# A change to a kernel

A Trainium2 kernel in raw Bass. Each change is traced through the code before it is run; then its result is given, and at the end why.

## The inputs

From the reference program:

~~~python
D_MODEL = 1024
BATCH = 1
SEQ = 512
DEPTH = 2
GRID_W = 64
CTX_LEN = 256
N_EVEN = (DEPTH + 1) // 2
N_ODD = DEPTH // 2
RMS_EPS = 1e-6
POOL_WIDTH = D_MODEL // 2
POOL_WINDOWS = (2, 4, 8, 16)
POOL_GROUP = POOL_WIDTH // len(POOL_WINDOWS)
HG_WIDTH = D_MODEL // 2
HG_HEAD_DIM = 128
HG_HEADS = HG_WIDTH // HG_HEAD_DIM
HG_CHUNK = 64
AB_IN = POOL_WIDTH + 5 * HG_WIDTH
AB_MIX = POOL_WIDTH + HG_WIDTH
ATT_HEAD_DIM = 128
ATT_HEADS = D_MODEL // ATT_HEAD_DIM
ATT_KV_HEADS = 2
ATT_GROUP = ATT_HEADS // ATT_KV_HEADS
ATT_IN = (ATT_HEADS + 2 * ATT_KV_HEADS) * ATT_HEAD_DIM
Q_BLOCK = 128
ROPE_THETA = 10000.0
FFN_HIDDEN = ((8 * D_MODEL + 3 * 256 - 1) // (3 * 256)) * 256
F32 = jnp.float32
N_A_LAYERS = DEPTH // 2
N_B_LAYERS = DEPTH - N_A_LAYERS
GATED_NORM_EPS = 1e-5
SSM_EXPAND = 2
SSM_D_INNER = SSM_EXPAND * D_MODEL
SSM_HEAD_DIM = 64
SSM_N_HEADS = SSM_D_INNER // SSM_HEAD_DIM
SSM_N_GROUPS = 8
SSM_D_STATE = 128
SSM_CONV = 4
SSM_CHUNK = 128
FFN_DIM = 2816
def setup_inputs(seed=0):
    out = dict(first_inputs(seed))
    for name, value in second_inputs(seed + 1).items():
        if name != "x":
            out[name + "_2"] = value
    return out
def setup_inputs(seed=0):
    import zlib
    import numpy as np
    out = dict(_drawn_inputs(seed))
    spreads = {}
    factors = {'norm_g': 2.796,
     'hg_lower': 8.0,
     'hg_onorm_g': 8.0,
     'att_qnorm_g': 8.0,
     'att_knorm_g': 8.0,
     'a_norm_2': 4.427,
     'ssm_conv_b_2': 4.906,
     'ssm_d_2': 200.0,
     'ssm_norm_2': 6.759,
     'kv_norm_2': 8.0,
     'b_norm_2': 8.0,
     'ffn_norm_2': 6.104}
    for name, (base, spread) in spreads.items():
        noise = np.random.default_rng([zlib.crc32(name.encode()), seed]).standard_normal(out[name].shape)
        drawn = base * np.exp(spread * noise) if base else spread * noise
        out[name] = __import__('jax').numpy.asarray(drawn.astype(out[name].dtype))
    for name, factor in factors.items():
        out[name] = (out[name] * factor).astype(out[name].dtype)
    return out
~~~

## The kernel

This version passes the check below. Parts that the changes do not touch are left out, as marked.

~~~python
import numpy as np
import concourse.bass as bass
from concourse import mybir
from contextlib import ExitStack
P = 128
D = 1024
ND = D // P
TL, TC = 512, 256
TA = TL + TC
HID = 2816
NH = HID // P
EPS = 1e-6
GEPS = 1e-5
RAW, SPL = 4, 2
KC = 11
NBANK = 4
CH = 128
NCH = TA // CH
HEADS = 4
LEVELS = (1, 2, 4, 8, 16, 32, 64)
DI = 2048
NG = 8
NSH = 32
SCALE = float(P) ** -0.5
# ... lines 25 to 42 left out
def upto(taken, n, seed=0):
    return taken[0], taken[1] + n + seed
# ... lines 45 to 47 left out
    def take(self, name, n):
        if name not in self.sems:
            self.sems[name], self.at[name] = self.make(name), 0
        base = self.at[name]
        self.at[name] += n
        return self.sems[name], base
def build(nc, xT, ctxT, cvec, vecs, cst, ada0n, ada0, ada1, w_ab_in, w_ab_out, w_pool, w_f0u, w_f0d, w_att_in, w_att_out,
# ... lines 55 to 58 left out
    with ctx:
# ... lines 60 to 69 left out
        K = 1024
# ... lines 71 to 82 left out
        ones = seq("ones", [P, P])
        ident = seq("ident", [P, P])
# ... lines 85 to 94 left out
        ps = [two[i // 2][:, 512 * (i % 2):512 * (i % 2) + 512] for i in range(8)]
# ... lines 96 to 101 left out
        def arena(name, shape, off, dt=f32):
            t = at(name, shape, A0 + off, dt)
            assert made[name][1] <= A0 + ARENA, name
            return t
# ... lines 106 to 115 left out
        cnt = Counts(lambda n: ctx.enter_context(nc.semaphore(n)))
# ... lines 117 to 120 left out
        mm_free = cnt.take("mm_free", 0)[0]
# ... lines 122 to 148 left out
            def dve(self, dve): pass
            def pe(self, pe): pass
# ... lines 151 to 156 left out
        third = (arena("third_hi", [P, 8, P], 132 * K, f32r), arena("third_lo", [P, 8, P], 136 * K, f32r))
# ... lines 158 to 161 left out
        class Side:
            def sp(self, sp, i, j): pass
            def act_first(self, act): pass
            def dve_first(self, dve): pass
# ... lines 166 to 176 stand in the diff
                self.side, self.gate_ctx, self.early, self.free_k = side or Side(), gate_ctx, early, free_k
                self.spl = 2 * SPL if hi_act else SPL
# ... lines 179 to 198 left out
            def sp(self, sp):
                def turn(i, a):
                    for j in range(RAW):
# ... lines 202 to 204 left out
                        sp.dma_start(w_raw[j][:, 0:self.kt], src).then_inc(raw_ready[j], 16)
# ... lines 206 to 245 left out
            def pe(self, pe):
# ... lines 247 to 281 left out
                def turn(i, a):
# ... lines 283 to 290 left out
                    for n in range(SPL if head else 0, self.per):
                        bank = self.bank(n)
                        pe.wait_ge(mm_free, self.tile0 + self.per * i + n + 1 + NBANK - self.per)
                        if isinstance(i, int) and i == 0 and n == 0 and self.first_after:
                            pe.wait_ge(mm_free, self.tile0 + 1 + NBANK - self.per + self.first_after)
                        both = self.ctx_rhs is not None and self.per * a + n >= self.ctx_from
                        first_tile = self.early is not None and not head and isinstance(i, int) and i == 0 and n == 0
                        for part in range(self.parts):
                            j = n * self.parts + part
                            s = j % self.spl
                            w_h, w_l = self.split(i, j)
# ... lines 302 to 309 stand in the diff
                                    if first_tile:
                                        pe.wait_ge(*self.early.tile_ready(k))
                                    nc.tensor.matmul(dst, w_h[:, k], hi, start=kk == 0, stop=False)
                                    nc.tensor.matmul(dst, w_h[:, k], lo, start=False, stop=False)
                                    last = nc.tensor.matmul(dst, w_l[:, k], hi, start=False,
                                                            stop=kk == self.parts * self.kt - 1)
                                    if self.free_k and isinstance(i, int) and self.per * i + n == self.tiles - 1 and k < self.kt - 1:
# ... lines 317 to 322 stand in the diff
            def act(self, act):
# ... lines 324 to 328 left out
            def round_hi(self, act, i, j):
# ... lines 330 to 332 left out
                nc.scalar.copy(s_hi[j % self.spl][:, 0:self.kt], w_raw[j][:, 0:self.kt]).then_inc(hi_done, 1)
# ... lines 334 to 337 left out
            def dve(self, dve):
                self.side.dve_first(dve)
                if self.evac_dve:
                    self.loops(dve, lambda i, a: self.evac_dve(self, dve, i, a))
                elif self.rows:
                    self.loops(dve, lambda i, a: self.rows.dve(dve, i, a))
            def tile(self, i, n):
                return SPL + self.chunk0 + RAW * i + (n + 1) * self.parts
            def bank(self, n):
                return n % NBANK if self.per == NBANK else n % 2
# ... lines 348 to 353 stand in the diff
                return (mm_free, NBANK + self.tile0 + self.tiles)
        class OutGemm(Phase):
            def __init__(self, w, parts, kt, rhs, tail, gate=None, k_gate=None, bank_gate=None, banks=(4, 5, 7, 0), t=TL,
                         ctx_rhs=None, ctx_banks=(), side=None, hi_act=False, bank_gate_at=3, led=0, after=None, third=None, third_free=None):
# ... lines 358 to 369 left out
            def place(self, c):
                g, r = divmod(c, 4 * self.parts)
                part, t = divmod(r, 4)
# ... lines 373 to 380 left out
            def ctx_out(self, t):
                return ps[self.ctx_banks[t % len(self.ctx_banks)]][:, 0:TC]
# ... lines 383 to 480 left out
            def dve(self, dve):
                for t in range(ND):
                    self.tail.dve(self, dve, t)
                    self.side.dve(dve, t, 0)
                self.tail.dve_end(dve)
# ... lines 486 to 500 left out
            def dve(self, dve, t):
                j = t - 1
                if 1 <= j:
                    dve.wait_ge(*upto(self.sq_ready, j + 1))
                    so_far = self.buf(0) if self.so_far is None else self.so_far
                    sig(nc.vector, nc.vector.tensor_tensor(self.buf(0) if j == ND - 2 else so_far, so_far, self.buf(j), ALU.add), self.sq_added)
            def pe(self, pe, t):
                out_ = ps[self.bank][:, 0:self.n]
                if t == ND - 2:
                    pe.wait_ge(*upto(self.sq_added, ND - 2))
                    nc.tensor.matmul(out_, ones[:], self.buf(0), start=True, stop=False)
                if t == ND - 1:
                    pe.wait_ge(*upto(self.sq_ready, ND))
                    nc.tensor.matmul(out_, ones[:], self.buf(t), start=False, stop=True).then_inc(self.sq_summed[0], 1)
# ... lines 515 to 519 left out
            def dve(self, g, dve, t):
                self.sum.dve(dve, t)
                dve.wait_ge(*g.tile_done(t))
                nc.vector.tensor_tensor(x[:, t], x[:, t], g.out(t), ALU.add).then_inc(mm_free, 1)
# ... lines 524 to 528 left out
            def pe(self, pe, t):
                self.sum.pe(pe, t)
# ... lines 531 to 564 left out
            def pe(self, pe, t):
                if t < ND - 1:
                    self.sum.pe(pe, t)
# ... lines 568 to 649 left out
            def pe(self, pe, t):
                self.sum.pe(pe, t)
# ... lines 652 to 756 left out
            def dve(self, g, dve, t):
                if t == ND - 1:
                    self.csum.dve(dve, t)
                super().dve(g, dve, t)
                if t < ND - 1:
                    self.csum.dve(dve, t)
            def pe(self, pe, t):
                self.sum.pe(pe, t)
                if t < ND - 1:
                    self.csum.pe(pe, t)
# ... lines 767 to 781 left out
            def dve(self, g, dve, t):
                self.sum.dve(dve, t)
            def pe(self, pe, t):
                self.sum.pe(pe, t)
# ... lines 786 to 812 left out
            def pe(self, pe):
                for k in range(self.nt):
                    pe.wait_ge(self.sq_ready[0], self.sq_ready[1] + k + 1)
                    nc.tensor.matmul(ps[6][:, 0:self.t], ones[:], self.bufs[k % 2][:, 0:self.t], start=k == 0,
                                     stop=k == self.nt - 1).then_inc(self.sq_summed[0], 1)
# ... lines 818 to 854 left out
            def ready(self, k):
                return (self.added[0], self.added[1] + k + 1)
# ... lines 857 to 890 left out
            def dve(self, dve):
                dve.wait_ge(*upto(self.c_ready, 1))
# ... lines 893 to 912 left out
            def dve(self, dve, i, a, part=0, parts=1):
                if a < self.until:
                    for q in range(part * self.per // parts, (part + 1) * self.per // parts):
                        self.rows.chunk(dve, self.first + self.per * i + q, (self.rows.m0 + self.first) // 2 + (self.per // 2) * i + q // 2, q % 2)
# ... lines 917 to 998 left out
            def pe(self, pe, t, q):
                if t == 1:
                    pe.wait_ge(*upto(self.sq, 1))
                    for k in range(ND):
                        last = nc.tensor.matmul(ps[1][:, 0:TC], ones[:], ch_sq[:, k], start=k == 0, stop=k == ND - 1)
                    last.then_inc(self.sum[0], 1)
# ... lines 1005 to 1066 left out
            def pe(self, pe, i, n):
                if (i, n) == (7, 1):
                    pe.wait_ge(*upto(self.folded, ND))
                    nc.tensor.matmul(ps[6][:], ones[:], self.acc, start=True, stop=True).then_inc(self.sum[0], 1)
# ... lines 1071 to 1107 left out
            def pe(self, pe, i, n):
                if (i, n) == (0, 2):
                    pe.wait_ge(*upto(self.sq, 1))
                    for k in range(ND):
                        last = nc.tensor.matmul(ps[6][:, 0:TC], ones[:], ch_sq[:, k], start=k == 0, stop=k == ND - 1)
                    last.then_inc(self.sum[0], 1)
# ... lines 1114 to 1212 left out
        f_ready = cnt.take("hg_f", 2 * HEADS)
        def z_evac_act(g, act, i, a):
            funcs = {0: [ACT.Copy] * 4, 1: [ACT.Silu] * 4}.get(a, [ACT.Silu, ACT.Sigmoid, ACT.Sigmoid, ACT.Copy])
            if a == 4:
                act.wait_ge(ada_used, 4 + 2 * 32)
# ... lines 1218 to 1223 stand in the diff
                nc.scalar.activation(dst[:, CTX], g.ctx_out(n), funcs[n]).then_inc(mm_free, 1)
                if a >= 2 and n >= 2:
# ... lines 1226 to 1228 left out
                    act.wait_ge(mm_free, NBANK + g.tile0 + 4 * i + n)
                    nc.scalar.activation(f, f, ACT.Identity, scale=omlv[:, d:d + 1], bias=lbv[:, d:d + 1]).then_inc(f_ready[0], 1)
# ... lines 1231 to 1244 left out
            def dve(self, dve):
                sig(nc.vector, nc.vector.tensor_tensor(small[:, 24:32], V("hg_lower", 0, 8), V("hg_lower", 8, 8), ALU.subtract), self.diff)
                dve.wait_ge(self.lb[0], self.lb[1] + 1)
                vstep(nc.vector.tensor_scalar(omlv, lbv, -1.0, 1.0, ALU.mult, ALU.add))
# ... lines 1249 to 1251 left out
        class Windows:
# ... lines 1253 to 1255 left out
            def dve(self, g, dve, turn):
                if turn == 0:
                    dve.wait_ge(phase_in, self.edges)
                    dve.wait_ge(mm_free, NBANK + g.tile0 + 4)
# ... lines 1260 to 1262 left out
                for w in (2 * turn, 2 * turn + 1):
                    u, half = z[:, w], 1 << w
                    nc.vector.tensor_copy(p_buf[2][:, 8:8 + TC], u[:, CTX])
                    vstep(nc.vector.tensor_copy(p_buf[2][:, 16 + TC:16 + TC + TL], u[:, LAT]))
                    src = 2
                    for j in range(w + 1):
                        step, dst = 1 << j, j % 2
                        n = PW - 2 * step + 1
                        vstep(nc.vector.tensor_tensor(p_buf[dst][:, 0:n], p_buf[src][:, 0:n], p_buf[src][:, step:step + n], ALU.add))
                        src = dst
                    s_ctx, s_lat = p_buf[src][:, 8 - half:8 - half + TC], p_buf[src][:, 16 + TC - half:16 + TC - half + TL]
                    for e, v in enumerate((s_ctx[:, 0:8], s_ctx[:, TC - 8:TC], s_lat[:, 0:8], s_lat[:, TL - 8:TL])):
                        last = nc.vector.tensor_tensor(v, v, p_edge[:, w, 8 * e:8 * e + 8], ALU.mult)
# ... lines 1276 to 1294 stand in the diff
                self.gate, self.windows, self.val = gate, windows, loaded(1)
# ... lines 1296 to 1302 stand in the diff
                self.rstd, self.o_read, self.gated = cnt.take("hg_rstd", n), cnt.take("hg_o_read", n), cnt.take("hg_gated", n)
# ... lines 1304 to 1307 left out
                for h in range(n + 1):
                    t = h - 1
# ... lines 1310 to 1315 stand in the diff
                    if t >= 0:
# ... lines 1317 to 1346 left out
            def chunks(self, *use):
                return self.slot(*use)[:, 0:TA].rearrange("p (c t) -> p c t", c=NCH)
            def ready(self, *use):
                return upto(self.in_ps, self.signalled.index(use) + 1)
            def freed(self, what, h, i=0):
# ... lines 1352 to 1365 left out
                return upto(self.pool_lo, self.pool_at.index(h) + 1)
# ... lines 1367 to 1406 stand in the diff
                def tail_kv(t, d):
# ... lines 1408 to 1411 left out
                    last.then_inc(self.in_ps[0], 1)
                def tail_o(t, part):
                    if part == 0:
                        open_slot("o", t)
                        pe.wait_ge(*upto(self.masked, 5 * t + 5))
                        pe.wait_ge(*upto(self.blocks, 2 * t + 2))
# ... lines 1418 to 1424 left out
                    if part:
                        last.then_inc(self.o_ready[0], 1)
                def tail_pool(g):
# ... lines 1428 to 1430 left out
                    pe.wait_ge(*upto(self.windows.ready, 4))
                    nc.tensor.matmul(dst[:, 0:512], p_w[:, g], z[:, g, 0:512], start=True, stop=True)
                    nc.tensor.matmul(dst[:, 512:TA], p_w[:, g], z[:, g, 512:TA], start=True, stop=True).then_inc(self.in_ps[0], 1)
                def tail_sum(t):
                    open_slot("sum", t)
                    dst, sq = self.slot("sum", t), z[:, 10 + 4 * t]
# ... lines 1437 to 1457 stand in the diff
                    else:
# ... lines 1459 to 1485 left out
                pe.wait_ge(*self.freed("sum", HEADS - 1))
            def keys(self, act, h):
                for d in range(2):
                    if h >= 2:
# ... lines 1490 to 1505 stand in the diff
                nc.scalar.preload_act_table_set(LN_EXP)
# ... lines 1507 to 1512 stand in the diff
                            if t >= 1:
# ... lines 1514 to 1523 stand in the diff
                    if h + 1 < HEADS:
                        self.keys(act, h + 1)
# ... lines 1526 to 1571 stand in the diff
                    nc.vector.tensor_tensor(ho, ho, z[:, 4 + t], ALU.mult).then_inc(self.gated[0], 1)
                def rest(t):
                    dve.wait_ge(*upto(self.mix_hi, t + 1))
                    nc.vector.tensor_tensor(mix_lo[4 + t][:], z[:, 11 + 4 * t], mix_hi[4 + t][:].bitcast(f32), ALU.subtract).then_inc(self.mix_lo[0], 1)
                def mask(h, l):
                    dve.wait_ge(*self.ready("level", h, l))
                    dve.wait_ge(*(upto(self.masked, 5 * h + l) if l else upto(self.diag, h + 1)))
                    m = hmask[:, l:l + 1].bitcast(mybir.dt.uint32).to_broadcast([P, NCH, P])
                    nc.vector.copy_predicated(hg_a[h % 2][:, :, :], m, self.chunks("level", h, l)).then_inc(self.masked[0], 1)
                def pool_lo(g):
                    dve.wait_ge(*upto(self.pool_hi, self.pool_at.index(g) + 1))
                    nc.vector.scalar_tensor_tensor(mix_lo[g][:], self.slot("pool", g)[:, 0:TA], V("pool_scale", g),
                                                   mix_hi[g][:].bitcast(f32), ALU.mult, ALU.subtract).then_inc(self.pool_lo[0], 1)
                def chain(t):
                    for d in range(2):
                        dve.wait_ge(*self.ready("kv", t, d))
                    dve.wait_ge(*upto(self.tree, 7 * t + 7))
                    if t >= 1:
                        dve.wait_ge(*upto(self.o_ready, t))
                    for i in range(NCH - 1):
                        for d in range(2):
# ... lines 1593 to 1596 left out
                            else:
                                last = nc.vector.tensor_copy(h_st[d][0][:], kv)
# ... lines 1599 to 1613 stand in the diff
                            rest(t - 1)
                        step(h, 1)
# ... lines 1616 to 1629 left out
                        step(h, 5)
                    if t >= 0:
# ... lines 1632 to 1640 stand in the diff
                rest(HEADS - 1)
            def prod(self, h, l, flat=False):
                n = TA >> l
                v = hg_t[:, :, TA - 2 * n:TA - n] if l else z[:, 9 + 4 * h:11 + 4 * h]
                return v if flat else v.rearrange("p d (n s) -> p d n s", s=2)
        def y_evac(dst, cdst=None):
            def act(g, act, i, a):
                for n in range(g.per):
# ... lines 1649 to 1654 left out
                    ins.then_inc(mm_free, 1)
# ... lines 1656 to 1756 left out
            def dve(self, dve):
                n = len(self.side.heads)
                self.heads(dve, 2, n - 1)
                self.q_rest(dve, 0)
                self.k_rest(dve, 0)
                self.scale(dve, n - 1)
# ... lines 1763 to 1866 left out
            def dve(self, dve, i, n):
                if (i, n) != (2, 3):
                    return
                for k in range(ND):
                    dve.wait_ge(*upto(self.hi, k + 1))
                    nc.vector.tensor_tensor(h_lo[:, k], ps[4 + k % 2][:], h_hi[:, k].bitcast(f32), ALU.subtract).then_inc(self.lo[0], 1)
# ... lines 1873 to 1880 left out
            def pe(self, pe):
                if not self.inside:
                    self.turn(pe)
# ... lines 1884 to 2005 left out
                        nc.vector.tensor_tensor(self.heads[h]["lo"], ps[6 + h % 2][:], self.heads[h]["hi"].bitcast(f32), ALU.subtract).then_inc(self.lo[0], 1)
# ... lines 2007 to 2822 left out
            def pe(self, pe):
                pe.sem_inc(chunk_done, SPL)
                pe.wait_ge(dve_step, 1)
                pe.wait_ge(const_in, 32)
# ... lines 2827 to 2830 left out
            def dve(self, dve):
                dve.wait_ge(*self.rms.done)
                for k in range(ND):
                    sig(nc.vector, nc.vector.scalar_tensor_tensor(y[:, k], x[:, k], V("final_norm", k), rstd[:], ALU.mult, ALU.mult), self.scaled)
# ... lines 2835 to 2857 left out
        AdaC(ada_bufs0, None)
# ... lines 2859 to 2866 stand in the diff
        gm = OutGemm(w_ab_out, 1, 8, lambda k: (mix_hi[k][:, LAT], mix_lo[k][:, LAT]), tail, ctx_rhs=lambda k: (mix_hi[k][:, CTX], mix_lo[k][:, CTX]),
                     k_gate=lambda k: upto(hg.pool_lo, 4) if k < 4 else upto(hg.mix_lo, k - 3), banks=(0, 1, 4), ctx_banks=(2, 3, 5), led=2, third=third, third_free=upto(hg.o_ready, HEADS - 1))
        hg.product = gm
# ... lines 2870 to 2872 left out
        def ffn_add(up, down, ap, evac, tail, early=None, first_after=0):
            g = Gemm(up, 2 * NH, 1, 8, hrhs, evac_act=evac.act, evac_dve=evac.dve, gate_k=ap and ap.tile_ready, table=ACT.Silu, early=early,
                     own=(third, fourth, fifth) if ap else (), own_after=ap and ap.total_begun, first_after=first_after)
# ... lines 2876 to 2879 left out
        gu = Gemm(w_f0u, 2 * NH, 1, 8, hrhs, evac_act=sw.act, evac_dve=sw.dve, gate_k=tail.tile_ready, table=ACT.Silu, side=rows1, peel=tuple(range(1, 11)),
                  own=(third, fourth0, fifth), own_after=tail.total_begun)
# ... lines 2882 to 2912 left out
        at_ = at1 = Attention([dict(q=(q_hi[h], z1_lo[:, h, 0:TL]), k=(k_hi[h // 4], z1_lo[:, 8 + h // 4]),
                              values=[v1[:, (h // 4) * 6 + c] for c in range(6)],
                              hi=o1_hi[h][:], lo=o1_lo[h][:]) for h in range(8)], rp, tk)
# ... lines 2916 to 2928 left out
        def conv_ffn(layer, up, down, before, r, first_after=0):
# ... lines 2930 to 2940 left out
        at_ = tk.attention = Dilated(gm, tk, ng.last_read)
        r = AddGainTail(vgain("ffn_norm", 8))
        gm = product(r, OutGemm(w_o, 1, 8, lambda k: (o2_hi[k][:], o2_lo[k][:]), r, k_gate=lambda k: upto(at_.lo, k + 1), banks=(0, 4, 5, 7), led=2))
        at_.out = gm
# ... lines 2945 to 2947 left out
        block = ctx.enter_context(nc.Block())
# ... lines 2949 to 3009 left out
    def chunks(w, kt, order=None):
        k, f = w.shape
        v = w.reshape(k // (kt * P), kt, P, f // P, P).transpose(3, 0, 2, 1, 4)
        if order is not None:
            v = v[order]
        return np.ascontiguousarray(v.reshape(-1, P, kt, P))
# ... lines 3016 to 3070 left out
~~~

## The check

Each version is built for the chip and then run in the instruction-level simulator with its race detector on. The run must end, and the outputs must be finite and agree with the reference within bounds. A version can fail by a data race, a semaphore race, a deadlock, NaN or inf, wrong values, a read of memory that it has not written, or a refusal by the build. The simulator fills memory that was never written with NaN and refuses most reads of bytes that still belong to an earlier tile.

## Change 1, to the kernel above

~~~diff
--- before.py
+++ after.py
@@ -166,11 +166,13 @@
             def act(self, act, i, q): pass
             def dve(self, dve, i, q): pass
             def pe(self, pe, i, n): pass
+            def pe_between(self, pe, i, n, part, k): pass
         class Gemm(Phase):
             def __init__(self, w, tiles, parts, kt, rhs, t=TL, ctx_rhs=None, ctx_from=0, evac_act=None, evac_dve=None,
                          peel=(), gate=None, gate_k=None, gate_c=None, rows=None, table=None, hi_act=False, side=None, gate_ctx=None,
-                         early=None, free_k=None, third=None, first_after=0, own=(), own_after=None):
+                         early=None, free_k=None, third=None, first_after=0, own=(), own_after=None, ctx_pairs=False):
                 super().__init__()
+                self.ctx_pairs = ctx_pairs
                 self.own, self.own_after = own, own_after
                 self.third, self.first_after, self.quad = third, first_after, len(own) == RAW - SPL + 1
                 self.seam_peel = tuple(sorted({1, 2, *peel})) if self.quad else None
@@ -302,8 +304,10 @@
                             pe.wait_ge(split_done, RAW + self.chunk0 + RAW * i + j + 1)
                             if both and self.gate_ctx:
                                 pe.wait_ge(*self.gate_ctx)
-                            for rhs, dst in ((self.rhs, ps[bank][:, 0:self.t]),) + (
-                                    ((self.ctx_rhs, self.ctx_out(n)),) if both else ()):
+                            for half, (rhs, dst) in enumerate(((self.rhs, ps[bank][:, 0:self.t]),) + (
+                                    ((self.ctx_rhs, self.ctx_out(n)),) if both else ())):
+                                if half and self.ctx_pairs:
+                                    pe.wait_ge(mm_free, self.tile0 + self.per * i + n - 1 + NBANK)
                                 for k in range(self.kt):
                                     kk = part * self.kt + k
                                     hi, lo = rhs(kk)
@@ -317,6 +321,8 @@
                                         last.then_inc(self.free_k, 1)
                                     if first_tile and k == 3:
                                         self.early.sum_last(pe)
+                                    if k < self.kt - 1:
+                                        self.side.pe_between(pe, i, n, half, k)
                             last.then_inc(chunk_done, 1)
                         self.side.pe(pe, i, n)
                 self.loops(pe, turn, self.seam_peel if self.quad else self.pe_peel)
@@ -348,6 +354,8 @@
             def out(self, n):
                 return ps[self.bank(n)][:, 0:self.t]
             def ctx_out(self, n):
+                if self.ctx_pairs:
+                    return ps[4 + n % 2][:, TC * (n // 2):TC * (n // 2) + TC]
                 return ps[4 + n][:, 0:TC]
             @property
             def all_read(self):
@@ -1218,6 +1226,8 @@
             if a == 4:
                 hg.keys(act, 0)
             for n in range(4):
+                if a == 5:
+                    hg.first_head(act, n)
                 act.wait_ge(chunk_done, g.tile(i, n))
                 dst = z[:, 4 * i + n]
                 nc.scalar.activation(dst[:, LAT], g.out(n), funcs[n])
@@ -1276,19 +1286,32 @@
                     vstep(last)
                     nc.vector.scalar_tensor_tensor(u[:, CTX], s_ctx, 0.5 / half, u[:, CTX], ALU.mult, ALU.subtract)
                     sig(nc.vector, nc.vector.scalar_tensor_tensor(u[:, LAT], s_lat, 0.5 / half, u[:, LAT], ALU.mult, ALU.subtract), self.ready)
-        hg_q = [[arena(f"hg_q{b}{d}", [P, TA], (6 * b + 3 * d if b else 132 + 3 * d) * K) for d in range(2)] for b in range(2)]
-        hg_k = [[arena(f"hg_k{b}{d}", [P, TA], (12 + 6 * b + 3 * d if b else 138 + 3 * d) * K) for d in range(2)] for b in range(2)]
-        hg_t = arena("hg_t", [P, 2, TA], 24 * K)
-        hg_a = [arena(f"hg_a{b}", [P, NCH, P], (30 + 3 * b) * K) for b in range(2)]
+        hg_qq = [arena(f"hg_qq{b}", [P, 2, TA], (6 if b else 132) * K) for b in range(2)]
+        hg_kk = [arena(f"hg_kk{b}", [P, 2, TA], (18 if b else 138) * K) for b in range(2)]
+        hg_q = [[hg_qq[b][:, 1 - d] for d in range(2)] for b in range(2)]
+        hg_k = [[hg_kk[b][:, d] for d in range(2)] for b in range(2)]
+        hg_kc = [arena(f"hg_kc{i}", [P, TA], 3 * i * K) for i in range(2)]
+        hg_t = arena("hg_t", [P, 2, TA], 120 * K)
+        hg_a = [arena(f"hg_a{b}", [P, NCH, P], 33 * K if b else 126 * K + 512) for b in range(2)]
         v_tok = [arena(f"v_tok{b}", [P, NCH, P], (36 + 3 * b) * K) for b in range(2)]
         k_tok = [arena(f"k_tok{d}", [P, NCH, P], (42 + 3 * d) * K) for d in range(2)]
-        h_st = [[arena(f"h_st{d}{i}", [P, P], 120 * K + 512 * (5 * d + i)) for i in range(NCH - 1)] for d in range(2)]
-        p_w = arena("p_w", [P, 4, P], 125 * K)
+        h_st = [[arena(f"h_st{d}{i}", [P, P], 12 * K + 512 * (5 * d + i)) for i in range(NCH - 1)] for d in range(2)]
+        p_w = arena("p_w", [P, 4, P], 30 * K)
         t_end = lambda b, d: small[:, 32 + 12 * b + 6 * d:38 + 12 * b + 6 * d]
         t_ends = lambda b: small[:, 32 + 12 * b:44 + 12 * b].rearrange("p (d c) -> p d c", d=2)
         mix_hi = [arena(f"mix_hi{k}", [P, TA], (48 + 3 * (k if k < 4 else 8 + 4 * (k - 4))) * K, f32r) for k in range(8)]
         mix_lo = [arena(f"mix_lo{k}", [P, TA], (48 + 3 * (4 + k if k < 3 else 10 if k == 3 else 9 + 4 * (k - 4))) * K, f32r) for k in range(8)]
         TAIL_POOL = {2: (0,), 3: (1,), 4: (2, 3)}
+        def both(v, half, n):
+            return bass.AP(v.tensor, v.offset, [list(v.ap[0]), [2 * half, n // (2 * half)], [TA + half, 2], [1, half]])
+        class FirstHead(Side):
+            def pe(self, pe, i, n):
+                if isinstance(i, int) and (i, n) == (5, 0):
+                    hg.diagonal(pe, 0)
+            def pe_between(self, pe, i, n, part, k):
+                at_ = ((1, 0, 6), (1, 1, 5), (2, 0, 2), (2, 0, 6), (2, 1, 4), (3, 0, 1), (3, 0, 6))
+                if isinstance(i, int) and i == 5 and (n, part, k) in at_:
+                    hg.level(pe, 0, at_.index((n, part, k)))
         class Hgrn(Phase):
             def __init__(self, gate, windows):
                 super().__init__()
@@ -1296,7 +1319,8 @@
                 n = HEADS
                 self.k_ready, self.q_ready = cnt.take("hg_k_ready", 2 * n), cnt.take("hg_q_ready", 2 * n)
                 self.tree = cnt.take("hg_tree", 7 * n)
-                self.stepped, self.half_in = cnt.take("hg_stepped", 14 * n), cnt.take("hg_half_read", 7 * n)
+                self.q_stepped, self.k_stepped = cnt.take("hg_stepped", 7 * n), cnt.take("hg_half_read", 7 * n)
+                self.kc = cnt.take("hg_kc", 7 * n)
                 self.diag, self.masked, self.blocks = cnt.take("hg_diag", n), cnt.take("hg_masked", 5 * n), cnt.take("hg_blocks", 2 * n)
                 self.v_read, self.k_read, self.chained = cnt.take("hg_v_read", n), cnt.take("hg_k_read", 2 * n), cnt.take("hg_chained", n)
                 self.o_ready, self.o_sq, self.sum_read = cnt.take("hg_o_ready", n), cnt.take("hg_o_sq", n), cnt.take("hg_sum_read", n)
@@ -1310,6 +1334,12 @@
                     def use(slot, *what):
                         self.place[what] = slot
                         self.uses.append(what)
+                    if h == 0:
+                        use(3, "diag", h)
+                        for l in range(7):
+                            use(3, "level", h, l)
+                        use(2, "v", h)
+                        continue
                     if h < n:
                         use(2, "diag", h)
                         use(7 * h % 2, "level", h, 0)
@@ -1367,40 +1397,46 @@
             def order(self, d):
                 return [1, 0, 5, 4, 3, 2] if d else list(range(NCH))
             def sp(self, sp):
-                sp.wait_ge(*upto(self.windows.ready, 4))
+                sp.wait_ge(*self.gate)
                 sp.dma_start(p_w[:, :, :], w_pool).then_inc(phase_in, 16)
+            def keys_of(self, h, l):
+                if h == 0:
+                    return z[:, 8 if l == 0 or l % 2 else 9]
+                return hg_kc[(7 * h + l) % 2][:, :]
+            def open_slot(self, pe, *use):
+                at_ = self.uses.index(use)
+                before = [u for u in self.uses[:at_] if self.place[u] == self.place[use]]
+                if before:
+                    pe.wait_ge(*self.freed(*before[-1]))
+                return self.chunks(*use)
+            def diagonal(self, pe, h):
+                dst, q = self.open_slot(pe, "diag", h), z[:, 8 + 4 * h]
+                pe.wait_ge(*upto(self.k_ready, 2 * h + 2))
+                for c in range(NCH):
+                    for d in range(2):
+                        last = nc.tensor.matmul(dst[:, c], hg_k[h % 2][d][:, c * CH:(c + 1) * CH], q[:, c * CH:(c + 1) * CH], start=d == 0, stop=d == 1)
+                last.then_inc(self.in_ps[0], 1)
+            def level(self, pe, h, l):
+                half, b = LEVELS[l], h % 2
+                dst = self.open_slot(pe, "level", h, l)
+                if l:
+                    pe.wait_ge(*upto(self.q_stepped, 7 * h + l))
+                else:
+                    pe.wait_ge(*upto(self.q_ready, 2 * h + 2))
+                pe.wait_ge(*upto(self.kc, 7 * h + l + 1))
+                for c in range(NCH):
+                    last = nc.tensor.matmul(dst[:, c], self.keys_of(h, l)[:, c * CH:(c + 1) * CH], both(hg_qq[b][:, 0, c * CH:(c + 1) * CH], half, CH), start=True, stop=True)
+                last.then_inc(self.in_ps[0], 1)
             def pe(self, pe):
-                pe.wait_ge(self.gate[0], self.gate[1] - 2)
-                def open_slot(*use):
-                    at_ = self.uses.index(use)
-                    before = [u for u in self.uses[:at_] if self.place[u] == self.place[use]]
-                    if before:
-                        pe.wait_ge(*self.freed(*before[-1]))
-                    return self.chunks(*use)
-                def level(h, l):
-                    half, b = LEVELS[l], h % 2
-                    dst = open_slot("level", h, l)
-                    for d in range(2):
-                        if l:
-                            pe.wait_ge(*upto(self.stepped, 14 * h + 2 * l + d - 1))
-                        else:
-                            pe.wait_ge(*upto(self.k_ready, 2 * h + d + 1))
-                            pe.wait_ge(*upto(self.q_ready, 2 * h + d + 1))
-                        for c in range(NCH):
-                            k, q = hg_k[b][d][:, c * CH:(c + 1) * CH], hg_q[b][d][:, c * CH:(c + 1) * CH]
-                            if d == 0:
-                                last = nc.tensor.matmul(dst[:, c], k, q, start=True, stop=True)
-                            else:
-                                first = lambda a: a.rearrange("p (n s t) -> p n s t", s=2, t=half)[:, :, 0]
-                                last = nc.tensor.matmul(first(dst[:, c]), k, first(q), start=True, stop=True)
-                        last.then_inc(self.in_ps[0] if d else self.half_in[0], 1)
+                open_slot = lambda *use: self.open_slot(pe, *use)
+                level = lambda h, l: self.level(pe, h, l)
                 def turned(dst, src, n):
                     for c in range(n):
                         last = nc.tensor.transpose(dst[:, c], src[:, c * CH:(c + 1) * CH], ident[:])
                     last.then_inc(self.in_ps[0], 1)
                 def tail_k(t, d):
                     dst = open_slot("k", t, d)
-                    pe.wait_ge(*upto(self.stepped, 14 * t + 13 + d))
+                    pe.wait_ge(*upto(self.k_stepped, 7 * t + 7))
                     for i, c in enumerate(self.order(d)[:-1]):
                         last = nc.tensor.transpose(dst[:, i], hg_k[t % 2][d][:, c * CH:(c + 1) * CH], ident[:])
                     last.then_inc(self.in_ps[0], 1)
@@ -1437,21 +1473,16 @@
                     pe.wait_ge(*upto(self.o_sq, t + 1))
                     nc.tensor.matmul(dst[:, 0:512], ones[:], sq[:, 0:512], start=True, stop=True)
                     nc.tensor.matmul(dst[:, 512:TA], ones[:], sq[:, 512:TA], start=True, stop=True).then_inc(self.in_ps[0], 1)
-                for h in range(HEADS + 1):
+                pe.wait_ge(*self.gate)
+                turned(open_slot("v", 0), z[:, 11], NCH)
+                for h in range(1, HEADS + 1):
                     t = h - 1
                     if h < HEADS:
-                        dst, q = open_slot("diag", h), z[:, 8 + 4 * h]
-                        pe.wait_ge(*upto(self.k_ready, 2 * h + 2))
-                        for c in range(NCH):
-                            for d in range(2):
-                                last = nc.tensor.matmul(dst[:, c], hg_k[h % 2][d][:, c * CH:(c + 1) * CH], q[:, c * CH:(c + 1) * CH], start=d == 0, stop=d == 1)
-                        last.then_inc(self.in_ps[0], 1)
+                        self.diagonal(pe, h)
                         level(h, 0)
                     if t >= 0:
                         tail_k(t, 0)
                         tail_k(t, 1)
-                    if h == 0:
-                        pe.wait_ge(*self.gate)
                     if h < HEADS:
                         level(h, 1)
                         turned(open_slot("v", h), z[:, 11 + 4 * h], NCH)
@@ -1490,16 +1521,48 @@
                         act.wait_ge(*upto(self.k_read, 2 * (h - 2) + 2))
                     act.wait_ge(*upto(f_ready, 2 * h + d + 1))
                     nc.scalar.activation(hg_k[h % 2][d][:], z[:, 9 + 4 * h + d], ACT.Identity, scale=-1.0, bias=ones[:, 0:1]).then_inc(self.k_ready[0], 1)
+            def joined(self, act, h, l):
+                if h == 0 and l == 0:
+                    act.wait_ge(*upto(self.q_ready, 2))
+                    act.wait_ge(*self.ready("diag", 0))
+                if h == 0 and l == 1:
+                    act.wait_ge(*self.ready("level", 0, 0))
+                if 7 * h + l >= 3:
+                    act.wait_ge(*self.ready("level", (7 * h + l - 2) // 7, (7 * h + l - 2) % 7))
+                if l:
+                    act.wait_ge(*upto(self.k_stepped, 7 * h + l))
+                    src, scale, bias = both(hg_kk[h % 2][:, 0], LEVELS[l], TA), 1.0, 0.0
+                else:
+                    src, scale, bias = both(z[:, 9 + 4 * h], 1, TA), -1.0, ones[:, 0:1]
+                dst = self.keys_of(h, l).rearrange("p (n s t) -> p n s t", s=2, t=LEVELS[l])
+                nc.scalar.activation(dst, src, ACT.Identity, scale=scale, bias=bias).then_inc(self.kc[0], 1)
+            def diagonal_out(self, act, h):
+                act.wait_ge(*self.ready("diag", h))
+                nc.scalar.copy(hg_a[h % 2][:, :, :], self.chunks("diag", h)).then_inc(self.diag[0], 1)
+            def block(self, act, h, l):
+                half, src = LEVELS[l], self.chunks("level", h, l)
+                act.wait_ge(*self.ready("level", h, l))
+                act.wait_ge(*upto(self.masked, 5 * h + 5))
+                for n in range(CH // (2 * half)):
+                    lo, hi = slice(2 * half * n, 2 * half * n + half), slice(2 * half * n + half, 2 * half * n + 2 * half)
+                    nc.scalar.copy(hg_a[h % 2][lo, :, hi], src[lo, :, hi])
+                    last = nc.scalar.copy(hg_a[h % 2][hi, :, lo], src[hi, :, lo])
+                last.then_inc(self.blocks[0], 1)
+            def first_head(self, act, n):
+                if n == 1:
+                    self.joined(act, 0, 0)
+                    act.wait_ge(*upto(self.windows.ready, 4))
+                    self.diagonal_out(act, 0)
+                    self.joined(act, 0, 1)
+                if n == 2:
+                    for l in range(2, 6):
+                        self.joined(act, 0, l)
+                if n == 3:
+                    self.joined(act, 0, 6)
+                    self.block(act, 0, 5)
+                    self.block(act, 0, 6)
             def act(self, act):
-                def block(h, l):
-                    half, src = LEVELS[l], self.chunks("level", h, l)
-                    act.wait_ge(*self.ready("level", h, l))
-                    act.wait_ge(*upto(self.masked, 5 * h + 5))
-                    for n in range(CH // (2 * half)):
-                        lo, hi = slice(2 * half * n, 2 * half * n + half), slice(2 * half * n + half, 2 * half * n + 2 * half)
-                        nc.scalar.copy(hg_a[h % 2][lo, :, hi], src[lo, :, hi])
-                        last = nc.scalar.copy(hg_a[h % 2][hi, :, lo], src[hi, :, lo])
-                    last.then_inc(self.blocks[0], 1)
+                block = lambda h, l: self.block(act, h, l)
                 def pool_hi(g):
                     act.wait_ge(*self.ready("pool", g))
                     nc.scalar.activation(mix_hi[g][:], self.slot("pool", g)[:, 0:TA], ACT.Copy, scale=V("pool_scale", g)).then_inc(self.pool_hi[0], 1)
@@ -1507,6 +1570,9 @@
                 act.wait_ge(*self.gate)
                 for h in range(HEADS + 1):
                     t = h - 1
+                    if 0 < h < HEADS:
+                        self.diagonal_out(act, h)
+                        self.joined(act, h, 1)
                     if t >= 0:
                         for d in range(2):
                             act.wait_ge(*self.ready("k", t, d))
@@ -1514,10 +1580,14 @@
                                 act.wait_ge(*upto(self.chained, t))
                             nc.scalar.copy(k_tok[d][:, 0:NCH - 1], self.chunks("k", t, d)[:, 0:NCH - 1]).then_inc(self.k_read[0], 1)
                     if h < HEADS:
+                        if h:
+                            self.joined(act, h, 2)
                         act.wait_ge(*self.ready("v", h))
                         if h >= 2:
                             act.wait_ge(*upto(self.o_ready, h - 1))
                         nc.scalar.copy(v_tok[h % 2][:, :, :], self.chunks("v", h)).then_inc(self.v_read[0], 1)
+                        if h:
+                            self.joined(act, h, 3)
                     else:
                         for g in TAIL_POOL[h]:
                             pool_hi(g)
@@ -1526,46 +1596,65 @@
                     if h < HEADS:
                         for g in TAIL_POOL.get(h, ()):
                             pool_hi(g)
+                        if h:
+                            self.joined(act, h, 4)
+                    sq = z[:, 10 + 4 * t]
                     if t >= 0:
-                        sq = z[:, 10 + 4 * t]
                         act.wait_ge(*upto(self.o_ready, t + 1))
                         sig(nc.scalar, nc.scalar.activation(sq, self.slot("o", t)[:, 0:TA], ACT.Square), self.o_sq)
+                    if 0 < h < HEADS:
+                        self.joined(act, h, 5)
+                    if t >= 0:
                         act.wait_ge(*self.ready("sum", t))
                         sig(nc.scalar, nc.scalar.activation(sq, self.slot("sum", t)[:, 0:TA], ACT.Ln, scale=1.0 / P, bias=epsv[:, 0:1]), self.sum_read)
                         nc.scalar.activation(sq, sq, ACT.Exp, scale=-0.5).then_inc(self.rstd[0], 1)
                     if h < HEADS:
-                        block(h, 5)
-                        block(h, 6)
+                        if h:
+                            self.joined(act, h, 6)
+                        if h + 1 < HEADS:
+                            self.joined(act, h + 1, 0)
+                        if h:
+                            block(h, 5)
+                            block(h, 6)
                     if t >= 0:
                         act.wait_ge(*upto(self.gated, t + 1))
                         nc.scalar.copy(mix_hi[4 + t][:], z[:, 11 + 4 * t]).then_inc(self.mix_hi[0], 1)
+            def queries(self, dve, h):
+                for d in range(2):
+                    if h >= 2:
+                        dve.wait_ge(*upto(self.o_ready, h - 1))
+                    dve.wait_ge(*upto(f_ready, 2 * h + d + 1))
+                    nc.vector.tensor_tensor(hg_q[h % 2][d][:], z[:, 8 + 4 * h], z[:, 9 + 4 * h + d], ALU.mult).then_inc(self.q_ready[0], 1)
             def dve(self, dve):
+                queries = lambda h: self.queries(dve, h)
+                def views(x_, l):
+                    return x_.rearrange("p (n s t) -> p n s t", s=2, t=LEVELS[l])
+                def keys(h, l):
+                    n = TA // (2 * LEVELS[l])
+                    t = self.prod(h, l)
+                    if l:
+                        dve.wait_ge(*upto(self.tree, 7 * h + l))
+                    else:
+                        dve.wait_ge(*upto(self.k_ready, 2 * h + 2))
+                        dve.wait_ge(*self.ready("diag", h))
+                    dve.wait_ge(*upto(self.kc, 7 * h + l + 1))
+                    for d in range(2):
+                        k = views(hg_k[h % 2][d], l)[:, :, d]
+                        last = nc.vector.tensor_tensor(k, k, t[:, d, :, 1 - d:2 - d].to_broadcast([P, n, LEVELS[l]]), ALU.mult)
+                    last.then_inc(self.k_stepped[0], 1)
+                    nxt = t_ends(h % 2) if l == 6 else self.prod(h, l + 1, flat=True)
+                    nc.vector.tensor_tensor(nxt, t[:, :, :, 0], t[:, :, :, 1], ALU.mult).then_inc(self.tree[0], 1)
                 def step(h, l):
-                    half, b = LEVELS[l], h % 2
-                    n = TA // (2 * half)
+                    n = TA // (2 * LEVELS[l])
+                    t = self.prod(h, l)
+                    keys(h, l)
+                    if l == 0:
+                        dve.wait_ge(*upto(self.q_ready, 2 * h + 2))
+                    dve.wait_ge(*self.ready("level", h, l))
                     for d in range(2):
-                        t = self.prod(h, l)[:, d]
-                        q, k = (x_[:, :].rearrange("p (n s t) -> p n s t", s=2, t=half) for x_ in (hg_q[b][d], hg_k[b][d]))
-                        qs, ks = (0, 1) if d else (1, 0)
-                        if l:
-                            dve.wait_ge(*upto(self.tree, 7 * h + l))
-                        else:
-                            dve.wait_ge(*upto(self.k_ready, 2 * h + d + 1))
-                            dve.wait_ge(*upto(self.q_ready, 2 * h + d + 1))
-                            dve.wait_ge(*self.ready("diag", h))
-                        dve.wait_ge(*(self.ready("level", h, l) if d else upto(self.half_in, 7 * h + l + 1)))
-                        nc.vector.tensor_tensor(q[:, :, qs], q[:, :, qs], t[:, :, ks:ks + 1].to_broadcast([P, n, half]), ALU.mult)
-                        nc.vector.tensor_tensor(k[:, :, ks], k[:, :, ks], t[:, :, qs:qs + 1].to_broadcast([P, n, half]), ALU.mult).then_inc(self.stepped[0], 1)
-                        if d == 0:
-                            t = self.prod(h, l)
-                            nxt = t_ends(h % 2) if l == 6 else self.prod(h, l + 1, flat=True)
-                            nc.vector.tensor_tensor(nxt, t[:, :, :, 0], t[:, :, :, 1], ALU.mult).then_inc(self.tree[0], 1)
-                def queries(h):
-                    for d in range(2):
-                        if h >= 2:
-                            dve.wait_ge(*upto(self.o_ready, h - 1))
-                        dve.wait_ge(*upto(f_ready, 2 * h + d + 1))
-                        nc.vector.tensor_tensor(hg_q[h % 2][d][:], z[:, 8 + 4 * h], z[:, 9 + 4 * h + d], ALU.mult).then_inc(self.q_ready[0], 1)
+                        q = views(hg_q[h % 2][d], l)[:, :, 1 - d]
+                        last = nc.vector.tensor_tensor(q, q, t[:, d, :, d:d + 1].to_broadcast([P, n, LEVELS[l]]), ALU.mult)
+                    last.then_inc(self.q_stepped[0], 1)
                 def gated(t):
                     dve.wait_ge(*upto(self.o_read, t + 1))
                     ho = z[:, 11 + 4 * t]
@@ -1599,15 +1688,10 @@
                         if i < NCH - 2:
                             vstep(last)
                     sig(nc.vector, last, self.chained)
-                queries(0)
-                dve.wait_ge(*self.gate)
                 dve.wait_ge(phase_in, self.windows.edges)
                 for h in range(HEADS + 1):
                     t = h - 1
                     if h < HEADS:
-                        dve.wait_ge(*self.ready("diag", h))
-                        nc.vector.tensor_tensor(hg_a[h % 2][:, :, :], self.chunks("diag", h), ident[:, :].unsqueeze(1).to_broadcast([P, NCH, P]),
-                                                ALU.mult).then_inc(self.diag[0], 1)
                         step(h, 0)
                         mask(h, 0)
                         if t >= 1:
@@ -1632,9 +1716,12 @@
                         dve.wait_ge(*upto(self.rstd, t + 1))
                         ho = z[:, 11 + 4 * t]
                         nc.vector.scalar_tensor_tensor(ho, self.slot("o", t)[:, 0:TA], V("onorm"), z[:, 10 + 4 * t], ALU.mult, ALU.mult).then_inc(self.o_read[0], 1)
+                    if h == 0:
+                        step(h, 6)
+                        dve.wait_ge(*self.gate)
                     if h + 1 < HEADS:
                         queries(h + 1)
-                    if h < HEADS:
+                    if 0 < h < HEADS:
                         step(h, 6)
                     if t >= 0:
                         gated(t)
@@ -2859,8 +2946,15 @@
         hp = HgPrep()
         wins = Windows(hp.val)
         turns0 = AdaTurns(rows0, 0, 8, 4)
+        def first_mixer_dve(g, dve, i, a):
+            if a < 4:
+                turns0.dve(dve, i, a)
+            else:
+                wins.dve(g, dve, a - 4)
+            if a == 4:
+                hg.queries(dve, 0)
         gm = Gemm(w_ab_in, 24, 1, 8, hrhs, ctx_rhs=crhs, evac_act=z_evac_act, peel=(1, 2, 3, 4, 5), gate_k=ap.tile_ready, gate_c=apc.tile_ready, rows=turns0, third=third,
-                  evac_dve=lambda g, dve, i, a: turns0.dve(dve, i, a) if a < 4 else wins.dve(g, dve, a - 4))
+                  evac_dve=first_mixer_dve, side=FirstHead(), ctx_pairs=True)
         AdaEnd(0, 16, 48, (1, 2, 3), (ada_used, 4 + 2 * 32))
         hg = Hgrn(gm.all_read, wins)
         tail = BothSeamTail(gain(0, 1), gain(0, 2), shift(0, 1))
~~~

### Trace

1. The hunks, in order.
   - `Side` gains `pe_between`.
   - `Gemm` gains `ctx_pairs`. With it, ctx results go to `ps[4 + n % 2]`, halves by `n // 2`, behind an `mm_free` wait. `pe_between` runs after each k below 7.
   - `z_evac_act` calls `hg.first_head` in turn 5.
   - Arena: `hg_qq`, `hg_kk`, `hg_kc`. `hg_t` moves to 120K, `hg_a[0]` to 126.5K, `h_st` to 12K, `p_w` to 30K.
   - `both` and `FirstHead` are new.
   - Semaphores: `stepped`/`half_in` become `q_stepped`/`k_stepped`, and `kc` is new.
   - Head 0 uses slot 3, and `v` uses slot 2.
   - SP waits on the gate. PE uses one matmul per chunk and level. ACT joins keys and copies diag. DVE splits `keys` from the query step.
   - The first gemm gets the side, the pairs and early `queries(0)`.

2. ctx banks. n=0,2 use bank 4 at columns 0 and 256; n=1,3 use bank 5. Does the `start=True` of n=2 disturb n=0? The Trainium skill's PSUM page says a first matmul clears the bits of the whole bank, and that a PE write beside an ACT read in one bank and quadrant is an error. The wait is `self.tile0 + self.per * i + n - 1 + NBANK`. At i=0, n=2 it needs one freed tile, n=0. At i=3, n=0 it needs 11, so tile 10 (old n=2, bank 4) is out. At i=5, n=3 it needs 22, so tile 21 is out. `mm_free` rises on the ctx activation, the last reader. ACT can free tile n-2 without PE reaching this half. Closed.

3. Which query and key does `both` pick? `hg_q[b][d] = hg_qq[b][:, 1 - d]`, so s=0 is q of d=1 in first halves and s=1 is q of d=0 at `TA + half`. The old code wrote d=0 everywhere and then overwrote first halves with d=1: the same queries. Keys: s=0 is k of d=0, s=1 is k of d=1, the opposite halves that the off-diagonal blocks need. The largest offset over TA is (TA-2h)+TA+h+h-1 = 2·TA-1, inside both planes. Each operand has one partition dim and three free dims, 128 moving elements per matmul. `z[:, 9]` and `z[:, 10]` are adjacent planes.

4. ACT now copies the full diag product, not only the diagonal. Do stray products survive? Masks for halves 1 to 16 cover every pair inside 32-blocks; `block` 5 and 6 cover halves 32 and 64. Every off-diagonal element is overwritten, and the diagonal keeps k0·q + k1·q. `mask` at l=0 waits on `diag`. Closed, given masks of that form.

5. Turn 5, PE against ACT against DVE.
   - PE `diagonal(0)` after n=0 needs `k_ready` 2, from `hg.keys(act, 0)` at a=4.
   - ACT before the n=1 evacuation: `joined(0,0)` needs `q_ready` 2 (DVE end of a=4) and diag. Then `windows.ready` 4 and `diagonal_out`.
   - PE at (1,0,6): level 0 needs `diag` 1 and `kc` 1; both are met. The main bank wait needs only tile 17.
   - ACT `joined(0,1)` needs level 0 and `k_stepped` 1, which DVE `keys(0,0)` gives.
   - PE at (1,1,5): level 1 needs masked 1, `q_stepped` 1, `kc` 2. The half needs tile 19.
   - ACT at n=2 joins 2 to 5. Join 3 needs level 1 and `k_stepped` 3; join 4 needs level 2 at (2,0,2); join 5 needs level 3 at (2,0,6) and `k_stepped` 5. None needs tile 22.
   - PE at (2,1,4): level 4 needs masked 4 and `kc` 5. That half needs tile 20, evacuated earlier.
   - PE at (3,0,1): level 5 needs masked 5 and `kc` 6. ACT at n=3: `joined(0,6)`, then `block(0,5)`, which frees slot 3 for level 6 at (3,0,6). `block(0,6)` follows it. No cycle in the printed order.

6. Is DVE free to enter `Hgrn.dve` then? Its old `self.gate` wait moved behind `step(0,6)`, so it does not wait for the gemm to end. `AdaEnd` lies between the two phases, and its DVE body is left out. If it waited on ACT or PE work after the gemm there would be a cycle; nothing printed shows one. `pe_peel` is also left out, and `isinstance(i, int)` must hold on PE in turn 5.

7. Head 0 keeps its joined keys in z8 and z9. `joined(0,0)` overwrites z8 after `q_ready` 2 and diag, its two other readers. `joined(0,2)` overwrites z9 after `k_stepped` 2. `keys(0,1)` stands after the query step 0 on DVE, a strict FIFO by the Trainium skill's TensorE page, and waits for tree 1. Join 3 waits for level 1 (z8), join 4 for level 2 (z9), join 5 for level 3, join 6 for level 4. `mix_hi[4]` on z8 comes after `joined(1,1)` has waited for level (0,6). `mix_lo[4]` on z9 follows DVE's own wait for (0,6). Closed.

8. Same-engine read after write on DVE, which the Trainium skill's VectorE page calls unsafe without a wait. `keys(l+1)` reads k of l through `kc`, which waited on `k_stepped`. Query step l+1 waits `ready("level", h, l+1)`, and PE waited `q_stepped` for it. The product tree uses `tree`. Key WAR: `keys` waits `kc` 7h+l+1 and, at l=0, diag.

9. `tail_k` now waits only `k_stepped` 7t+7, where the old count covered q too. Is q stale in `tail_o`? `chain(t)` stands after `step(t, 6)` on DVE and signals `chained`. The read of q beside `h_st` lies in left-out lines, which must wait on `chained` for the state. That covers q.

10. `kc` buffers, h≥1. Index 7 goes to buffer 1, index 8 to buffer 0, index 9 waits level index 7. `joined(3,0)`, index 21, waits index 19. The total is 28 increments and the last use waits for 28. First writes to 0–6K come after the ACT gate.

11. `in_ps` order. Uses for h=0: diag, seven levels, v. PE emits exactly these, v after the gate. `diagonal(1)` on slot 2 waits for v of head 0. Slot 1 for level (1,0) is behind `pe.wait_ge(*self.gate)`.

12. Arena. 0–6 kc, 6–12 qq1, 12–17 `h_st`, 18–24 kk1, 30–32 `p_w`, 33–36 a1, 36–48 tokens: disjoint and written after the gate. Before the gate: `hg_t` 120–126K, a0 126.5–129.5K, q0 and k0 132–144K. `queries(0)` over `third_hi` waits `f_ready` 2, so PE is past turn 2. `hg_t` is written by DVE after the windows and `hg_a[0]` after `windows.ready` 4. What else occupies 127–129.5K is left out. The `hg_a[0]` rewrite at h=2 follows ACT's `o_ready` 1 wait. SP's gate wait holds back only weights for later phases.

13. Later heads. `joined(1,5)` follows ACT's `o_ready` 1 and `joined(1,6)` follows the sum. PE must issue `tail_o` before level 5 and `tail_sum` before level 6; those lines are left out. DVE `step(h,5)` stands before the `rstd` wait, and `queries(h+1)` before `step(h,6)` needs o_ready h and `f_ready`. No cycle is printed.

14. Weighing. Nothing printed fails. The riskiest new access is `joined(0,2)` over z9 in the running gemm, closed by `act.wait_ge(*upto(self.k_stepped, 7 * h + l))`. The remaining doubts, a hang through `AdaEnd` or a race in 127–129.5K, rest on unseen lines. The forecast is that it passes.

Verdict before the run: it passes the check (chance of passing: 73 in 100).

### Result

The version passed the check. It also gave the right result on a Trainium2 chip.

## Why change 1 passed

A near version failed with a data race:

~~~text
PsumBankConflict: PSUM bank conflict (core 0): Activation READ(two2) and the earlier PE WRITE(two2) both use PSUM bank 4, partitions 0-31, and nothing orders them: the earlier instruction is PE instruction #180 and engine Activation is only synchronized with PE instructions through #143.
Prior Instruction I-11106 :  PE Matmult out=[dt.float32@two2_set+256:[[1024, 128], [1, 256]]] in=[dt.float32r@c_hi_81_set+768:[[2048, 128], [1, 256]], dt.float32r@third_hi_87_set+384:[[1024, 128], [1, 128]]] start_tensor_calc=False stop_tensor_calc=False tile_size=(128, 128) tile_position=(0, 0) 
[cut]
~~~

From that version to this one:

~~~diff
--- before.py
+++ after.py
@@ -307,4 +307,6 @@
                             for half, (rhs, dst) in enumerate(((self.rhs, ps[bank][:, 0:self.t]),) + (
                                     ((self.ctx_rhs, self.ctx_out(n)),) if both else ())):
+                                if half and self.ctx_pairs:
+                                    pe.wait_ge(mm_free, self.tile0 + self.per * i + n - 1 + NBANK)
                                 for k in range(self.kt):
                                     kk = part * self.kt + k
@@ -1522,4 +1524,5 @@
             def joined(self, act, h, l):
                 if h == 0 and l == 0:
+                    act.wait_ge(*upto(self.q_ready, 2))
                     act.wait_ge(*self.ready("diag", 0))
                 if h == 0 and l == 1:
~~~

The tightest place is the pair of ctx results that `return ps[4 + n % 2][:, TC * (n // 2):TC * (n // 2) + TC]` puts in one bank: n=0 and n=2 in bank 4, n=1 and n=3 in bank 5.

The main wait, `self.tile0 + self.per * i + n + 1 + NBANK - self.per`, lets PE run up to four tiles ahead. The ctx half needs the tighter `pe.wait_ge(mm_free, self.tile0 + self.per * i + n - 1 + NBANK)`. Counted above `tile0 + NBANK`, n=2 of turn 0 needs one freed tile. The ctx activation carries `.then_inc(mm_free, 1)`, so ACT has then read the other half of bank 4.

The near version lacks that wait. Its message names PE writing `two2_set+256` from `c_hi`, the n=2 half of bank 4. Activation reads bank 4, likely the n=0 half, and is synchronized with PE only through #143, while the write is #180. Column ranges differ, but the rule goes by bank and quadrant. It comes from the message and the PSUM page, which says that a different address in the same bank and quadrant still collides.

The differing `q_ready` wait guards z8, which `joined(0,0)` overwrites while DVE's `queries` may read it. The message does not concern it; that race alone is not run.

The trace in hindsight. Step 2 decided it: it asked about two results in one bank and closed it with the wait that the near version lacks. Its counts 1, 11 and 22 recount correctly. Step 7 also closed z8 with `q_ready` 2, the other differing line. 

Step 14 ranked the z9 overwrite as riskiest, though the recorded failure was at step 2's place.

Steps 4, 6, 9, 12 and 13 leaned on left-out lines: the mask contents, the `AdaEnd` body and peel, the reads in `tail_o`, the users of 127–129.5K, and PE's order of tails and levels. The result settles the hang doubt at `AdaEnd` and the arena doubt for this version.

To carry over. When two PE results are packed into different columns of one PSUM bank, and the other engine's read of one does not wait for PE's write of the other, check that PE's write waits for that read, counted by bank and quadrant, because a reuse wait sized for the old one-result-per-bank layout is too loose.
